# FFN input stored in a blocked per-token-tile DRAM layout, with by-token resident operands and residual added by accumulating DMA

A Trainium2 kernel in Tile, reviewed for correctness before it was run.

## The reference

~~~python
import jax, jax.numpy as jnp
from jax import lax
import numpy as np
D_MODEL = 1024
BATCH = 1
SEQ = 2048
DEPTH = 1
CHUNK = 64
D_MIX = D_MODEL
SWA_HEAD_DIM = 64
SWA_HEADS = (D_MIX // 2) // SWA_HEAD_DIM
SWA_KV_HEADS = 2
SWA_WIDTH = SWA_HEADS * SWA_HEAD_DIM
SWA_KV_WIDTH = SWA_KV_HEADS * SWA_HEAD_DIM
WINDOW = 128
WINDOW_CHUNKS = WINDOW // CHUNK
HGRN_HEAD_DIM = 128
HGRN_WIDTH = D_MIX - SWA_WIDTH
HGRN_HEADS = HGRN_WIDTH // HGRN_HEAD_DIM
IN_SIZES = (SWA_WIDTH, SWA_KV_WIDTH, SWA_KV_WIDTH,
            HGRN_WIDTH, HGRN_WIDTH, HGRN_WIDTH, HGRN_WIDTH)
D_IN = sum(IN_SIZES)
IN_SPLITS = [int(v) for v in np.cumsum(IN_SIZES)[:-1]]
MEM_LEN = 256
XATTN_HEADS = 4
XATTN_HEAD_DIM = D_MODEL // XATTN_HEADS
D_FF = ((8 * D_MODEL // 3 + 255) // 256) * 256
RMS_EPS = 1e-6
NEG_INF = -1e30
kernel_name = "hymba_swa_sink_hgrn2_xattn_layer"
def rms_norm(x, g):
    xf = x.astype(jnp.float32)
    y = xf * lax.rsqrt(jnp.mean(xf * xf, axis=-1, keepdims=True) + RMS_EPS)
    return (y * g.astype(jnp.float32)).astype(x.dtype)
def swa_with_sinks(q, k, v, sinks):
    B, T, Hq, Dh = q.shape
    Hkv = k.shape[2]
    G = Hq // Hkv
    NC = T // CHUNK
    WC = WINDOW_CHUNKS
    L = (WC + 1) * CHUNK
    qc = q.reshape(B, NC, CHUNK, Hkv, G, Dh)
    pad = ((0, 0), (WC * CHUNK, 0), (0, 0), (0, 0))
    kc = jnp.pad(k, pad).reshape(B, NC + WC, CHUNK, Hkv, Dh)
    vc = jnp.pad(v, pad).reshape(B, NC + WC, CHUNK, Hkv, Dh)
    kband = jnp.concatenate([kc[:, j:j + NC] for j in range(WC + 1)], axis=2)
    vband = jnp.concatenate([vc[:, j:j + NC] for j in range(WC + 1)], axis=2)
    band_chunk = jnp.arange(NC)[:, None] - WC + jnp.arange(WC + 1)[None, :]
    valid = jnp.repeat(band_chunk >= 0, CHUNK, axis=1)
    s = jnp.einsum('bnqhgd,bnkhd->bnhgqk', qc, kband).astype(jnp.float32) * (Dh ** -0.5)
    s = jnp.where(valid[None, :, None, None, None, :], s, NEG_INF)
    sink = jnp.broadcast_to(sinks.astype(jnp.float32).reshape(1, 1, Hkv, G, 1, 1),
                            (B, NC, Hkv, G, CHUNK, 1))
    p = jax.nn.softmax(jnp.concatenate([s, sink], axis=-1), axis=-1)[..., :L]
    o = jnp.einsum('bnhgqk,bnkhd->bnqhgd', p.astype(v.dtype), vband)
    return o.reshape(B, T, Hq * Dh)
def hgrn2(q, f_logit, i, g, lb, onorm_g):
    B, T, H, Dk = q.shape
    Dv = i.shape[-1]
    NC = T // CHUNK
    f32 = jnp.float32
    qf = jax.nn.silu(q.astype(f32)) * (Dk ** -0.5)
    lbf = lb.astype(f32)
    f = lbf + (1.0 - lbf) * jax.nn.sigmoid(f_logit.astype(f32))
    kf = 1.0 - f
    logf = jnp.log(f)
    def chunks(a):
        return a.reshape(B, NC, CHUNK, H, a.shape[-1]).transpose(0, 3, 1, 2, 4)
    qc, kc, vc, lc = chunks(qf), chunks(kf), chunks(i.astype(f32)), chunks(logf)
    b = jnp.cumsum(lc, axis=3)
    b_mid = b[:, :, :, CHUNK // 2 - 1:CHUNK // 2]
    b_last = b[:, :, :, CHUNK - 1:CHUNK]
    A = jnp.einsum('bhnqd,bhnkd->bhnqk', qc * jnp.exp(b - b_mid), kc * jnp.exp(b_mid - b))
    causal = jnp.tril(jnp.ones((CHUNK, CHUNK), dtype=bool))
    A = jnp.where(causal, A, 0.0)
    o_intra = jnp.einsum('bhnqk,bhnkv->bhnqv', A, vc)
    kv = jnp.einsum('bhnkd,bhnkv->bhndv', kc * jnp.exp(b_last - b), vc)
    decay = jnp.exp(b_last[:, :, :, 0, :])
    def step(S, inp):
        d, u = inp
        return d[..., None] * S + u, S
    S0 = jnp.zeros((B, H, Dk, Dv), f32)
    _, S_prev = lax.scan(step, S0, (jnp.moveaxis(decay, 2, 0), jnp.moveaxis(kv, 2, 0)))
    S_prev = jnp.moveaxis(S_prev, 0, 2)
    o_inter = jnp.einsum('bhnqd,bhndv->bhnqv', qc * jnp.exp(b), S_prev)
    o = (o_intra + o_inter).transpose(0, 2, 3, 1, 4).reshape(B, T, H, Dv)
    o = rms_norm(o, onorm_g) * jax.nn.silu(g.astype(f32))
    return o.reshape(B, T, H * Dv).astype(q.dtype)
def cross_attention(u, m, wq, wk, wv, wo):
    B, T, _ = u.shape
    M = m.shape[1]
    q = (u @ wq).reshape(B, T, XATTN_HEADS, XATTN_HEAD_DIM)
    k = (m @ wk).reshape(B, M, XATTN_HEADS, XATTN_HEAD_DIM)
    v = (m @ wv).reshape(B, M, XATTN_HEADS, XATTN_HEAD_DIM)
    s = jnp.einsum('bthd,bmhd->bhtm', q, k).astype(jnp.float32) * (XATTN_HEAD_DIM ** -0.5)
    p = jax.nn.softmax(s, axis=-1).astype(v.dtype)
    o = jnp.einsum('bhtm,bmhd->bthd', p, v).reshape(B, T, D_MODEL)
    return o @ wo
def setup_inputs(seed: int = 0) -> dict:
    key = jax.random.key(seed)
    ks = jax.random.split(key, 24)
    f32 = jnp.float32
    def nrm(k, shape, scale):
        return jax.random.normal(k, shape, f32) * scale
    def gain(k, shape):
        return 1.0 + 0.05 * jax.random.normal(k, shape, f32)
    return {
        "x": nrm(ks[0], (BATCH, SEQ, D_MODEL), 1.0),
        "mem": nrm(ks[1], (BATCH, MEM_LEN, D_MODEL), 1.0),
        "w_in": nrm(ks[2], (DEPTH, D_MODEL, D_IN), D_MODEL ** -0.5),
        "sinks": nrm(ks[3], (DEPTH, SWA_HEADS), 0.5),
        "hgrn_lb": nrm(ks[4], (DEPTH + 1, HGRN_WIDTH), 0.1),
        "hgrn_onorm": gain(ks[5], (DEPTH, HGRN_HEAD_DIM)),
        "w_out": nrm(ks[6], (DEPTH, D_MIX, D_MODEL), D_MIX ** -0.5),
        "g_mix_pre": gain(ks[7], (DEPTH, D_MODEL)),
        "g_mix_post": gain(ks[8], (DEPTH, D_MODEL)),
        "g_mem": gain(ks[9], (DEPTH, D_MODEL)),
        "g_x_pre": gain(ks[10], (DEPTH, D_MODEL)),
        "g_x_post": gain(ks[11], (DEPTH, D_MODEL)),
        "wq_x": nrm(ks[12], (DEPTH, D_MODEL, D_MODEL), D_MODEL ** -0.5),
        "wk_x": nrm(ks[13], (DEPTH, D_MODEL, D_MODEL), D_MODEL ** -0.5),
        "wv_x": nrm(ks[14], (DEPTH, D_MODEL, D_MODEL), D_MODEL ** -0.5),
        "wo_x": nrm(ks[15], (DEPTH, D_MODEL, D_MODEL), D_MODEL ** -0.5),
        "g_ffn_pre": gain(ks[16], (DEPTH, D_MODEL)),
        "g_ffn_post": gain(ks[17], (DEPTH, D_MODEL)),
        "w_gate": nrm(ks[18], (DEPTH, D_MODEL, D_FF), D_MODEL ** -0.5),
        "w_up": nrm(ks[19], (DEPTH, D_MODEL, D_FF), D_MODEL ** -0.5),
        "w_down": nrm(ks[20], (DEPTH, D_FF, D_MODEL), D_FF ** -0.5),
    }
def reference(x, mem, w_in, sinks, hgrn_lb, hgrn_onorm, w_out, g_mix_pre, g_mix_post,
              g_mem, g_x_pre, g_x_post, wq_x, wk_x, wv_x, wo_x, g_ffn_pre, g_ffn_post,
              w_gate, w_up, w_down):
    B, T, _ = x.shape
    lb_all = jnp.cumsum(jax.nn.softmax(hgrn_lb.astype(jnp.float32), axis=0), axis=0)
    h = x
    for l in range(DEPTH):
        u = rms_norm(h, g_mix_pre[l])
        z = u @ w_in[l]
        qa, ka, va, qh, fh, ih, gh = jnp.split(z, IN_SPLITS, axis=-1)
        ya = swa_with_sinks(qa.reshape(B, T, SWA_HEADS, SWA_HEAD_DIM),
                            ka.reshape(B, T, SWA_KV_HEADS, SWA_HEAD_DIM),
                            va.reshape(B, T, SWA_KV_HEADS, SWA_HEAD_DIM),
                            sinks[l])
        hv = HGRN_WIDTH // HGRN_HEADS
        yh = hgrn2(qh.reshape(B, T, HGRN_HEADS, HGRN_HEAD_DIM),
                   fh.reshape(B, T, HGRN_HEADS, HGRN_HEAD_DIM),
                   ih.reshape(B, T, HGRN_HEADS, hv),
                   gh.reshape(B, T, HGRN_HEADS, hv),
                   lb_all[l].reshape(HGRN_HEADS, HGRN_HEAD_DIM),
                   hgrn_onorm[l])
        y = jnp.concatenate([ya, yh.astype(ya.dtype)], axis=-1) @ w_out[l]
        h = h + rms_norm(y, g_mix_post[l])
        u = rms_norm(h, g_x_pre[l])
        m = rms_norm(mem, g_mem[l])
        y = cross_attention(u, m, wq_x[l], wk_x[l], wv_x[l], wo_x[l])
        h = h + rms_norm(y, g_x_post[l])
        u = rms_norm(h, g_ffn_pre[l])
        y = (jax.nn.silu(u @ w_gate[l]) * (u @ w_up[l])) @ w_down[l]
        h = h + rms_norm(y, g_ffn_post[l])
    return h
_drawn_inputs = setup_inputs
def setup_inputs(seed=0):
    import zlib
    import numpy as np
    out = dict(_drawn_inputs(seed))
    spreads = {}
    factors = {'sinks': 8.0, 'hgrn_lb': 5.468}
    for name, (base, spread) in spreads.items():
        noise = np.random.default_rng([zlib.crc32(name.encode()), seed]).standard_normal(out[name].shape)
        drawn = base * np.exp(spread * noise) if base else spread * noise
        out[name] = __import__('jax').numpy.asarray(drawn.astype(out[name].dtype))
    for name, factor in factors.items():
        out[name] = (out[name] * factor).astype(out[name].dtype)
    return out
~~~

## The kernel before

This version passed the check below.

Parts that the change does not touch are left out, as marked.

~~~python
import contextlib
import itertools
import numpy as np
import concourse.bacc as _bacc
import concourse.bass as bass
import concourse.tile as tile
from concourse import bass_utils, mybir
from concourse.masks import make_identity
F32 = mybir.dt.float32
F32R = mybir.dt.float32r
I32 = mybir.dt.int32
AF = mybir.ActivationFunctionType
ALU = mybir.AluOpType
AX = mybir.AxisListType
P = 128
T = 2048
D = 1024
M = 256
DIN = 2816
DFF = 2816
KT = D // P
NFF = DFF // P
NB = 2
TB = T // NB
NPB = TB // P
NT = T // P
EPS = 1e-6
BIG = 1e30
C_KA, C_VA, C_QH, C_FH, C_IH, C_GH = 512, 640, 768, 1280, 1792, 2304
def f32(ap):
    return ap.bitcast(F32)
def tc_pool(tc, name):
    return tc.tile_pool(name=name, bufs=2, space=bass.MemoryType.PSUM, reuse_waits="tile")
FOUR = {k: (k, 2) for k in "gtsh"}
MOST = dict(g=("m", 6), t=("m", 6), s=("s", 2), h=("s", 2))
class Layer:
# ... lines 37 to 41 left out
    def small(self, role, w=1):
        self._n += 1
        return self.sm.tile([P, w], F32, tag=role, name=f"{role}_{self._n}")
    def io_tile(self, tag):
        self._n += 1
        return self.io.tile([P, D], F32, tag=tag, name=f"{tag}_{self._n}", bufs=3 if tag == "x" else 2)
# ... lines 48 to 50 left out
    def bank(self, kind):
        self._n += 1
        tag, bufs = self.kinds[kind]
        return self.psum.tile([P, 512], F32, tag=tag, name=f"ps{tag}_{self._n}", bufs=bufs)
    def load(self, dst, src):
        self.nc.sync.dma_start(dst, src)
    def store(self, dst, src):
        self.nc.sync.dma_start(dst, src)
    def gain_tile(self):
        self._n += 1
        return self.gp.tile([P, D], F32, tag="g", name=f"g_{self._n}")
    def extra_tile(self):
        self._n += 1
        return self.st_pool.tile([P, D], F32, tag="extra", name=f"extra_{self._n}", bufs=1)
# ... lines 65 to 101 left out
    def raw_tile(self):
        self._n += 1
        return self.wp.tile([P, D], F32, tag="raw", name=f"raw_{self._n}", bufs=3)
    def split_tiles(self):
        self._n += 1
        hi = self.wp.tile([P, D], F32R, tag="hi", name=f"whi_{self._n}", bufs=2)
        lo = self.wp.tile([P, D], F32R, tag="lo", name=f"wlo_{self._n}", bufs=2)
        return hi, lo
    def split(self, raw, hi, lo, engine="P"):
        self.split2(raw, hi, lo, engine)
    def wcols(self, w, c0, engine="P"):
        raw = self.raw_tile()
        self.load(raw.rearrange("p (k c) -> p k c", k=KT), w[:, c0:c0 + P].rearrange("(k p) c -> p k c", p=P))
        hi, lo = self.split_tiles()
        self.split(raw, hi, lo, engine)
        return (hi.rearrange("p (k c) -> p k c", k=KT), lo.rearrange("p (k c) -> p k c", k=KT))
    def mm3(self, ps, pairs):
        nc = self.nc
        n = len(pairs)
        for i, ((ah, al), (bh, bl)) in enumerate(pairs):
            nc.tensor.matmul(ps, ah, bh, start=(i == 0), stop=False)
            nc.tensor.matmul(ps, ah, bl, start=False, stop=False)
            nc.tensor.matmul(ps, al, bh, start=False, stop=(i == n - 1))
    def run(self):
# ... lines 126 to 128 left out
        kw = dict(reuse_waits="tile")
        self.z_d = tc.dram_tile([DIN, T], F32, name="z_d")
        self.y_d = tc.dram_tile([NT, P, D], F32, name="y_d")
        self.un_d = tc.dram_tile([NPB, 2, P, 512], F32, name="un_d")
        self.h1t_d = tc.dram_tile([NT, 2, P, 512], F32, name="h1t_d")
        self.pt_d = tc.dram_tile([NT, 2, P, 512], F32, name="pt_d")
        self.h1_d = tc.dram_tile([T, D], F32, name="h1_d")
        self.h2_d = tc.dram_tile([T, D], F32, name="h2_d")
        self.qk_d = tc.dram_tile([D, D], F32, name="qk_d")
        self.vo_d = tc.dram_tile([D, D], F32, name="vo_d")
        self.u_d = tc.dram_tile([KT, P, T], F32, name="u_d")
        self.h_d = tc.dram_tile([NFF, P, T], F32, name="hid_d")
        self.y2_d = tc.dram_tile([T, D], F32, name="y2_d")
        with (
            tc.tile_pool(name="cst", bufs=1) as self.cst,
            tc.tile_pool(name="sm", bufs=3, **kw) as self.sm,
            tc.tile_pool(name="edge", bufs=1, side="right") as edge,
        ):
            self.consts()
            for pool in (self.cst, edge):
                nc.gpsimd.memset(pool.tile([P, 24], F32, name="pad"), 0.0)
            with (
                tc.tile_pool(name="gp", bufs=1, **kw) as self.gp,
                tc.tile_pool(name="big", bufs=4, **kw) as self.big,
            ):
                self.mix()
    def mix(self):
        tc, I = self.tc, self.I
        kw = dict(reuse_waits="tile")
        with contextlib.ExitStack() as left:
            def pool(name, at, **k):
                return at.enter_context(tc.tile_pool(name=name, bufs=1, **k, **kw))
            self.mc = pool("mc", left)
            self.r_x = self.cst.tile([P, NT], F32, name="r_x")
            with (
                tc.tile_pool(name="t1", bufs=3, **kw) as self.ts,
                tc.tile_pool(name="t2", bufs=3, **kw) as self.tb,
                tc.tile_pool(name="s1", bufs=2, side="right", **kw) as self.st_pool,
# ... lines 167 to 175 left out
            with tc.tile_pool(name="sw", bufs=1, side="right", **kw) as self.sw:
# ... lines 177 to 198 left out
            with tc.tile_pool(name="xp", bufs=1, side="right", **kw) as self.xp:
# ... lines 200 to 221 left out
            with (
                tc.tile_pool(name="t3", bufs=3, **kw) as self.ts,
                tc.tile_pool(name="t4", bufs=3, **kw) as self.tb,
                tc.tile_pool(name="s3", bufs=2, side="right", **kw) as self.st_pool,
# ... lines 226 to 233 left out
    def consts(self):
        nc = self.nc
        self.ident = self.cst.tile([P, P], F32, name="ident")
        make_identity(nc, self.ident)
        self.mhalf = self.cst.tile([P, 8], F32, name="mhalf")
        nc.vector.memset(self.mhalf, -0.5)
    def fold_cross(self):
        nc, ph = self.nc, self.xp
        gx = ph.tile([P, KT], F32, name="gx")
# ... lines 243 to 245 left out
        mT = [ph.tile([P, KT, M], F32R, name=f"mT{i}") for i in range(2)]
        raw_tile = self.raw_tile
        turn = itertools.count()
        def split_tiles():
# ... lines 250 to 252 left out
            return [ph.tile([P, D], F32R, tag=f"w{x}", name=f"w{x}_{self._n}") for x in ("hi", "lo")]
# ... lines 254 to 259 left out
        def projected(w):
            dst = [ph.tile([P, KT, M], F32R, tag=f"kv{i}", name=f"kv{i}_{self._n}") for i in range(2)]
# ... lines 262 to 322 left out
    def mix_consts(self):
        nc, ph = self.nc, self.mc
        I = self.I
        lb = ph.tile([P, 2, 4], F32, name="lb")
# ... lines 327 to 331 left out
        self.fa = ph.tile([P, 4], F32, name="fa")
        self.fb = ph.tile([P, 4], F32, name="fb")
        nc.vector.tensor_scalar(self.fa, t, 0.25, 0.75, ALU.mult, ALU.add)
        nc.vector.tensor_scalar(self.fb, t, -0.25, 0.25, ALU.mult, ALU.add)
        self.sink = ph.tile([P, 8], F32, name="sink")
        self.load(self.sink, I["sinks"][0:1, :].broadcast_to([P, 8]))
        self.nsink = ph.tile([P, 8], F32, name="nsink")
        nc.vector.tensor_scalar_mul(self.nsink, self.sink, -1.0)
        on = ph.tile([P, 1], F32, name="on_raw")
        self.load(on, I["hgrn_onorm"].rearrange("r p -> p r"))
        self.onorm = ph.tile([P, 1], F32, name="onorm")
        nc.vector.tensor_scalar_mul(self.onorm, on, 0.5)
        self.reset = ph.tile([P, 8, 64], F32, name="reset")
        nc.vector.memset(self.reset, 1.0)
        nc.vector.memset(self.reset[:, :, 0:1], 0.0)
        self.dl = ph.tile([P, 4, T // 64 + 1], F32, name="dl")
        nc.vector.memset(self.dl[:, :, 0:1], 0.0)
        self.G = ph.tile([P, NT, 4, 2], F32, name="G")
        self.G1 = ph.tile([P, NT, 4], F32, name="G1")
    def zero_tiles(self):
        nc, ph = self.nc, self.hg
        self.wmask = self.sw.tile([P, M], F32, name="wmask")
# ... lines 354 to 356 left out
        cm = self.io.tile([P, P], F32, tag="u", name="cm", bufs=2)
# ... lines 358 to 360 left out
        self.cmask = ph.tile([P, P], I32, name="cmask")
        nc.vector.tensor_copy(self.cmask, cm)
        self.atz = []
        for i in range(2):
            a = ph.tile([P, 4, P], F32, name=f"atz{i}")
# ... lines 366 to 368 left out
        self.W = ph.tile([P, 4, P], F32, tag="W", name="W0", bufs=2)
        nc.gpsimd.memset(self.W, 0.0)
    ORDER = [(4, 5), (0, 1), (2, 3)] + [(10 + h, 6 + h) for h in range(4)] + [(c, c + 1) for c in range(14, 22, 2)]
    def pair_tile(self):
        self._n += 1
        return self.st_pool.tile([P, 2, D], F32, tag="pair", name=f"pair_{self._n}", bufs=5)
# ... lines 375 to 393 left out
    def in_first(self):
        nc, I = self.nc, self.I
        stage = []
        def x_loads(s, tiles):
            if tiles[0] == 0:
                stage.append(self.tb.tile([P, 4, D], F32, tag="T", name=f"x0_{s}", bufs=3))
# ... lines 400 to 432 left out
        def later(i, *at):
# ... lines 434 to 436 left out
            for q in range(2):
                self.split2(raw[q, 1][:, :, i * P:(i + 1) * P], *parts(1, i, q), "P")
        for s in range(2):
            for q in range(2):
                self._n += 1
                raw[q, s] = self.pair_tile().rearrange("p a d -> p (a d)").rearrange("p (k t) -> p k t", k=4)
        for q in range(2):
            for s in range(2):
                T[key[q, s]] = self.big.tile([P, 2, 4, 512], F32R, tag="big", name=f"u0_{q}{s}")
        second = {}
        def fetch():
            for s in range(2):
                for q in range(2):
# ... lines 450 to 453 left out
                    yield
        beside = [(), (0,), (1, 2), (3,), (4,), (5,), (6,), (7,), (), (), (), ()]
        get = fetch()
        tokens = [[] for _ in range(len(self.ORDER) + 1)]
        blocks = [("s",) + self.in_block(*p, tokens[i], tokens[i + 1], beside[i + 1], get if i > 9 else (), i < 2,
                                         None if i else lambda: x_loads(0, (2, 3)))
                  for i, p in enumerate(self.ORDER)]
        plain = [b[1:4] + ([],) for b in blocks[:2]]
        blocks[:2] = ([(k, stream, out, lambda: iter(()), keep) for k, (stream, out, _, keep) in zip("qu", plain)]
                      + [("v", lambda kind: iter([None]), out, after, keep) for _, out, after, keep in plain])
        phases = self.phases([(lambda i, j, a, n: raw[i, j][:, a:a + n, :], 4, blocks, None, {})], T)
        PE, ACT, DVE, POOL = (getattr(mybir.EngineType, e) for e in ("PE", "Activation", "DVE", "Pool"))
        next(phases)
        self.turns("h", 36)
        x_loads(1, (0, 1))
        scaled(0, 0)
        b0 = first(0, "sh")
# ... lines 471 to 474 left out
        with self.queued(self.traced(POOL), self.traced(DVE)):
            next(phases)
        b1 = first(1, "gt")
        a1, v1 = self.traced(ACT), self.traced(DVE)
        next(phases)
        next(phases)
        x_loads(1, (2, 3))
        scaled(0, 2, a0, v1)
# ... lines 483 to 487 left out
        with self.queued(self.traced(PE)):
            next(phases)
        b3 = first(3, "sh")
        a3, v3 = self.traced(ACT), self.traced(DVE)
        with self.queued(self.traced(PE)):
            next(phases)
        with self.queued(a3):
            for i, b in ((1, b1), (2, b2), (3, b3)):
# ... lines 496 to 513 left out
        for s in range(2):
            u.append([])
            for q in range(2):
                self._n += 1
                t = self.big.tile([P, 2, 4, 512], F32R, tag="big", name=f"u1_{q}{s}")
# ... lines 519 to 528 left out
        S = list(stream)
# ... lines 530 to 539 left out
    def in_block(self, ca, cb, x, ahead, beside, get, plain, between):
# ... lines 541 to 552 left out
        def out(i, j, a, b):
            c0 = (ca, cb)[i] * P
            if plain:
                self._n += 1
                t = self.st_pool.tile([P, 512], F32, tag="part", name=f"zp_{self._n}", bufs=3)
# ... lines 558 to 573 left out
            else:
                self._n += 1
                t = self.st_pool.tile([P, 512], F32, tag="part", name=f"th_{self._n}", bufs=3)
# ... lines 577 to 640 left out
    def decays(self, b, h, f, e1, e2):
        nc = self.nc
        NCB = TB // 64
# ... lines 644 to 668 left out
    def swa_front(self, n, kinds):
# ... lines 670 to 675 left out
        for g in range(2):
            qd = ph.tile([P, 4, P], F32, tag="qd", name=f"qd{n}_{g}", bufs=2)
# ... lines 678 to 680 left out
            q = ph.tile([P, 4, P], F32R, tag="qs", name=f"qs{n}_{g}", bufs=2)
# ... lines 682 to 684 left out
        kr = ph.tile([P, 2, M], F32, tag="kr", name=f"kr{n}")
        kl = ph.tile([P, 2, M], F32R, tag="kl", name=f"kl{n}")
        kh = ph.tile([P, 2, M], F32R, tag="kh", name=f"kh{n}")
# ... lines 688 to 692 left out
        vr = ph.tile([P, P], F32, tag="vr", name=f"vr{n}")
# ... lines 694 to 696 left out
        vst = ph.tile([P, 2, P], F32R, tag="vst", name=f"vst{n}", bufs=3)
# ... lines 698 to 703 left out
        S = []
        for g in range(2):
            mn = self.small("w_mn", 4)
            den = self.small("w_den", 4)
            for i2 in range(2):
                s = ph.tile([P, 2, M], F32, tag="S", name=f"S{n}_{g}{i2}", bufs=6)
# ... lines 710 to 735 left out
    def swa_back(self, n, kinds, S, vs):
# ... lines 737 to 740 left out
        ys = ph.tile([P, 4, P], F32, tag="ys", name=f"ys{n}")
        for g in range(2):
            t = []
            for kb in range(nk):
# ... lines 745 to 748 left out
                th = ph.tile([P, 512], F32R, tag="pth", name=f"pth{n}_{g}{kb}", bufs=3)
                tl = ph.tile([P, 512], F32R, tag="ptl", name=f"ptl{n}_{g}{kb}", bufs=2)
# ... lines 751 to 762 left out
    def hgrn_front(self, n, kinds):
# ... lines 764 to 766 left out
        kinds = itertools.cycle(kinds)
        def get(t, c):
            self.load(t, z[c:c + 512, t0:t0 + P].rearrange("(h p) t -> p h t", p=P))
            return t
        def new(tag, bufs=1, w=P):
            return ph.tile([P, 4, w], F32, tag=tag, name=f"{tag}{n}", bufs=bufs)
# ... lines 773 to 803 left out
    def hgrn_state(self, n, kinds, kt, vt):
        nc, ph = self.nc, self.hg
        prev = self.W
        W = self.W = ph.tile([P, 4, P], F32, tag="W", name=f"W{n}", bufs=2)
# ... lines 808 to 812 left out
    def hgrn_out(self, n, kinds, q6, at, vt, W):
        nc, ph = self.nc, self.hg
        sg = ph.tile([P, 4, P], F32, tag="sg", name=f"sg{n}")
# ... lines 816 to 822 left out
        on = ph.tile([P, 4, P], F32, tag="on", name=f"on{n}")
# ... lines 824 to 832 left out
    def hgrn_last(self, n, kinds, on, sg):
# ... lines 834 to 837 left out
        nc.vector.scalar_tensor_tensor(sg, ps.rearrange("p (h t) -> p h t", h=4), self.onorm[:, 0:1], sg,
                                       ALU.mult, ALU.mult)
        self.store(self.y_d[n, :, 512:1024], sg.rearrange("p k t -> p (k t)"))
    def hgrn(self, pairs, kinds):
        f, o = {}, {}
        for n in itertools.chain(pairs, (None, None)):
# ... lines 844 to 846 left out
            if f:
                m, (q6, at, kt, vt) = f.popitem()
                o[m] = self.hgrn_out(m, kinds, q6, at, vt, self.W)
                self.hgrn_state(m, kinds, kt, vt)
            if n is not None:
                f[n] = self.hgrn_front(n, kinds)
            yield
    def swa(self, pairs, kinds):
        last = None
        for n in itertools.chain(pairs, (None,)):
            cur = None if n is None else (n, kinds(n)) + self.swa_front(n, kinds(n))
            if last is not None:
                self.swa_back(*last)
            last = cur
            yield
    STEPS = {"s": (1, 5, 6, 3, 7, 2, 4), "p": (1, 2, 8, 3), "q": (1, 2), "u": (1, 2), "v": (8, 3)}
    TAKES = {"s": (1,) * 7, "p": (2, 2, 0, 0), "q": (4, 0), "u": (2, 2), "v": (0, 0)}
    BLOCK = {1: (0, 0), 8: (0, 1), 2: (1, 0), 3: (1, 1)}
    def split2(self, raw, hi, lo, engine):
        if engine == "A":
            self.nc.scalar.activation(hi, raw, AF.Copy)
        else:
            self.nc.gpsimd.tensor_scalar(hi, raw, 1.0, 1.0, ALU.mult, ALU.mult)
        self.nc.vector.tensor_tensor(lo, raw, f32(hi), ALU.subtract)
    CHAIN = (5, 7, 6, 4)
    def resident(self, get, nk, key, dst, keep, sums):
        nc = self.nc
        halves = [(0, (nk + 1) // 2), ((nk + 1) // 2, nk)]
        def fetched(a, b):
            if key in self.BLOCK:
                return get(*self.BLOCK[key], a, b - a), None
            if sums:
                return get(key, None, a, b - a), None
            if key == 5:
                return get(0, 1, a, b - a), get(0, 0, a, b - a)
            if key == 7:
                return get(1, 1, a, b - a), get(0, 1, a, b - a)
            if key == 6:
                return keep[7][len(src)], get(0, 0, a, b - a)
            return get(1, 0, a, b - a), keep[6][len(src)]
        def split(a, b, t, o):
            if o is not None:
                nc.vector.tensor_tensor(t, t, o, ALU.add if key == 6 else ALU.subtract)
            self.split2(t, dst[:, 0, a:b], dst[:, 1, a:b], "A")
        src = []
        for a, b in halves:
            t, o = fetched(a, b)
            src.append(t)
            if key in (6, 7):
                keep[key] = src
            yield lambda a=a, b=b, t=t, o=o: split(a, b, t, o)
    def combined(self, get, nk, dst):
        nc = self.nc
        halves = [(0, (nk + 1) // 2), ((nk + 1) // 2, nk)]
        for a, b in halves:
            def put(key, t, o, op):
                with self.behind():
                    nc.vector.tensor_tensor(t, t, o, op)
                self.store(dst[self.CHAIN.index(key), :, a * 512:b * 512], t.rearrange("p k d -> p (k d)"))
            for x, y, key in (((0, 1), (0, 0), 5), ((1, 1), (0, 1), 7), (None, (0, 0), 6), (None, (1, 0), 4)):
                if x:
                    t = get(0, *x, a, b - a)
                o = get(1, *y, a, b - a)
                for _ in range(3):
                    yield
                if key == 4:
                    put(4, o, t, ALU.subtract)
                else:
                    put(key, t, o, ALU.add if key == 6 else ALU.subtract)
                yield
    @contextlib.contextmanager
    def behind(self):
        with contextlib.ExitStack() as at:
            for e in (mybir.EngineType.Activation, mybir.EngineType.DVE):
                if self.last.get(e) is not None:
                    at.enter_context(self.tc.issue_after(self.last[e]))
            yield
# ... lines 924 to 928 left out
    def streamed(self, load, nk, kind, engine=None, tiles=False, blocked=False):
# ... lines 930 to 934 left out
        for j in range(2):
            self._n += 1
            t = self.ts.tile([P, 4, 256], F32, tag="raw", name=f"sraw_{self._n}", bufs=self.raws)
# ... lines 938 to 949 left out
        if kind == "u":
            t = self.tb.tile([P, 4, 2, 4, P], F32R, tag="T", name="S_u", bufs=3)
            room += [t[:, i] for i in range(4)]
        def made(src, e):
            self._n += 1
            t = room.pop(0) if room else self.ts.tile([P, 2, 4, P], F32R, tag="S", name=f"S_{self._n}", bufs=5)
# ... lines 956 to 958 left out
        def combine(a, b, op):
            self._n += 1
            t = self.st_pool.tile([P, 4, P], F32, tag="sum", name=f"sum_{self._n}", bufs=3)[:, :nk, :]
# ... lines 962 to 988 left out
    def seven(self, S, T, nk, out, addend):
# ... lines 990 to 993 left out
        def copy(ps, i, j):
            self._n += 1
            t = self.st_pool.tile([P, 512], F32, tag="part", name=f"part_{self._n}", bufs=3)
# ... lines 997 to 1024 left out
    def eight(self, S, T, nk, out):
        for kind in "uv":
            keep = keep if kind == "v" else []
            yield from self.plain(S, T, nk, out, keep, kind)
    def plain(self, S, T, nk, out, keep, kind):
        x, y = self.bank("g"), self.bank("t")
        if kind == "q":
# ... lines 1032 to 1064 left out
    def phases(self, jobs, first, prologue=None):
# ... lines 1066 to 1079 left out
        if first:
            for i, p in enumerate(first):
# ... lines 1082 to 1085 left out
                slots[i] = ("A", uses[k][-1], i)
        def fetch(n, tile):
            def get(i, j, a, c):
                t = tile().rearrange("p (k d) -> p k d", d=512)[:, :c]
                if j is None:
                    self.load(t.rearrange("p k d -> p (k d)"), jobs[n][3][self.CHAIN.index(i), :, a * 512:(a + c) * 512])
                else:
                    jobs[n][0](t, i, j, a, c)
                return t
            return jobs[n][0] if first else get
        def lag(k):
            return 2 if k[1] in self.BLOCK or jobs[k[0]][3] is not None else 0
        def split(g):
            if pending and pending[0][0] <= g:
                _, k, f = pending.pop(0)
                f()
                left[k] -= 1
                return True
            return False
        def half(g, tile):
            if current[0] is None:
                if not queue:
                    return False
                free = min(slots, key=lambda s: s[1])
                if free[1] > g:
                    return False
                n, p, _ = k = queue.pop(0)
                slots.remove(free)
                slots.append((free[0], uses[k][-1], free[2]))
                self._n += 1
                dst = (self.big if free[0] == "A" else self.tb).tile(
                    [P, 2, 4, 512], F32R, tag="big" if free[0] == "A" else "T", name=f"T_{self._n}",
                    bufs=4 if free[0] == "A" else 3)[:, :, :jobs[n][1]]
                T[k] = dst
                left[k] = 2
                current[:] = [(k, self.resident(fetch(n, tile), jobs[n][1], p, dst, keep[n], jobs[n][3] is not None)), 0]
            k, f = current[0]
            pending.append((g + lag(k), k, next(f)))
            current[1] += 1
            if current[1] == 2:
                next(f, None)
                current[0] = None
            return True
        class Ready(dict):
            def __getitem__(_, p):
                q = next(q for q in range(g, len(steps)) if steps[q][2] == p)
                n, i, _ = steps[q]
                key = (n, p, i > len(jobs[n][2]) // 2 if p == 8 else 0)
                while left.get(key, 1):
                    if not split(len(steps)):
                        assert half(g - 1, self.row_tile), (g, key, queue[:3], slots)
                return T[key]
        blocks = [b for job in jobs for b in job[2]]
        streams, ready, made = [], [], [0]
        def stream(at):
            if at < len(blocks):
                streams.append(blocks[at][1](blocks[at][0]))
                next(streams[-1])
        def upto(count):
            while made[0] < count:
                s = next(streams[0], None)
                if s is None:
                    streams.pop(0)
                    continue
                ready.append(s)
                made[0] += 1
        if not first:
# ... lines 1153 to 1162 left out
            yield
        after = []
        g = 0
        at = 0
        self.last = {}
        fresh = False
        for _, nk, bl, _, beside in jobs:
            for i, (kind, _, out, follow, addend) in enumerate(bl):
                stream(at + 1)
                after += [f() for f in beside.get(i, ())]
                run = (self.seven(ready, Ready(), nk, out, addend) if kind == "s" else
                       self.eight(ready, Ready(), nk, out) if kind == "p" else
                       self.plain(ready, Ready(), nk, out, addend, kind))
                change = kind == "s" and i == len(bl) - 1
                for q in range(len(self.STEPS[kind])):
                    for _ in range(1 if g or not first else 3):
# ... lines 1179 to 1185 left out
                    for _ in range(1 if kind == "s" else 2):
                        for f in list(after):
                            if next(f, after) is after:
                                after.remove(f)
                        if pending and lag(pending[0][1]):
# ... lines 1191 to 1194 left out
                        if not first or g > 1:
                            half(g, self.row_tile)
                    if change or kind == "s" and fresh:
                        split(g)
                        if change and q in (0, 3, 6):
                            half(g, self.row_tile)
                    g += 1
                after.append(follow())
# ... lines 1203 to 1207 left out
    def transposed(self, y, t):
# ... lines 1209 to 1216 left out
        return tv
    def blocked(self, y, t):
        for h in range(2):
            hs = slice(h * 512, (h + 1) * 512)
            self.nc.vector.transpose(t[:, hs].rearrange("p (b k j) -> p b k j", b=4, k=4),
                                     y[:, hs].rearrange("p (k b i) -> p b k i", b=4, k=4))
        return t
    def store_blocked(self, dst, t):
        for a in range(4):
            self.store(dst[:, :, a * P:(a + 1) * P].rearrange("h (b i) s -> i (h b) s", b=4),
                       t[a * 32:(a + 1) * 32, :].rearrange("i (g s) -> i g s", g=8))
    def store_transposed(self, dst, n, tv):
        self.store(dst[:, :, n * P:(n + 1) * P].rearrange("k p t -> p k t"), tv)
    def w_out(self, t, i, j, k0, n):
        for s in range(1 if i else 2):
            d = t if i else t[64 * s:64 * s + 64]
            r = 512 + k0 * P if i else 256 * s + 64 * k0
            p = P if i else 64
            self.load(d, self.I["w_out"][r:r + p * n, j * 512:(j + 1) * 512].rearrange("(k p) d -> p k d", p=p))
    def sums(self, name, src, nk, *tiles):
        dst = self.tc.dram_tile([4, P, nk * 512], F32, name=name)
        def get(which, i, j, k0, n):
            t = tiles[which]().rearrange("p (k d) -> p k d", d=512)[:, :n]
            src(t, i, j, k0, n)
            return t
        return dst, lambda: self.combined(get, nk, dst)
    def token_sums(self, a, o, n):
        nc = self.nc
        nc.vector.tensor_tensor(a[:, 4:8], a[:, 4:8], a[:, 0:4], ALU.subtract)
        nc.vector.tensor_tensor(a[:, 0:4], a[:, 0:4], o[:, 0:4], ALU.subtract)
        yield
        nc.vector.tensor_tensor(o[:, 0:4], o[:, 0:4], a[:, 4:8], ALU.add)
        nc.vector.tensor_tensor(o[:, 4:8], o[:, 4:8], o[:, 0:4], ALU.subtract)
        for c, t in enumerate((a[:, 0:4], a[:, 4:8], o[:, 0:4], o[:, 4:8])):
            self.store(self.u0_s[c].rearrange("p (k t) -> p k t", k=4)[:, :, n * P:(n + 1) * P], t)
        yield
    def jobs(self):
        I = self.I
        def weights(src, r0, nk):
            return lambda t, i, j, k0, n: self.load(
                t, src[r0 + (i * nk + k0) * P:r0 + (i * nk + k0 + n) * P, j * 512:(j + 1) * 512]
                .rearrange("(k p) d -> p k d", p=P))
        def ffn_u(b):
            return lambda t, i, j, k0, n: self.load(
                t, self.u_d[4 * i + k0:4 * i + k0 + n, :, b * TB + j * 512:b * TB + (j + 1) * 512]
                .rearrange("k p t -> p k t"))
        def kinds(blocks, n=0, last="p"):
            return [("p" if i < n else last if i == len(blocks) - 1 else "s",) + b for i, b in enumerate(blocks)]
        def sums(name, src, nk, other=None):
            return self.sums(name, src, nk, self.extra_tile, other or self.gain_tile)
        def in_turn(*what):
            return lambda: itertools.chain.from_iterable(w() for w in what)
        qk, vo = weights(self.qk_d, 0, 4), weights(self.vo_d, 0, 4)
        down = [(weights(I["w_down"], f0 * P, nk), f0, nk) for f0, nk in ((0, 3), (6, 4), (14, 4))]
        qk_s, vo_s = sums("qk_s", qk, 4, self.row_tile), sums("vo_s", vo, 4)
        u_s = sums("u_s", ffn_u(1), 4)
        self.u0_s = self.tc.dram_tile([4, P, 4 * 512], F32, name="u0_s")
        d_s = [sums(f"d_s{c}", src, nk) for c, (src, _, nk) in enumerate(down)]
        jobs = [(self.w_out, 4, kinds([self.mixed_block(n) for n in range(0, NT, 2)], 1), self.out_sums, {1: [qk_s[1]]}),
                (qk, 4, kinds([self.score_block(n) for n in range(0, NT, 2)]), qk_s[0], {1: [vo_s[1]]}),
                (vo, 4, kinds([self.value_block(n) for n in range(0, NT, 2)]), vo_s[0], {})]
        for b in range(NB):
            beside = {2: [in_turn(*(d[1] for d in d_s))]} if b else {4: [u_s[1]]}
            jobs.append((ffn_u(b), 4, kinds([blk for f in range(0, NFF, 2) for blk in self.hidden_blocks(b, f)], 0, "s"),
                         u_s[0] if b else self.u0_s, beside))
        for c, (src, f0, nk) in enumerate(down):
            jobs.append((src, nk, kinds([self.down_block(c, f0, nk, n) for n in range(0, NT, 2)], 0, "s"), d_s[c][0], {}))
        return jobs
    def row_tile(self):
        self._n += 1
        return self.st_pool.tile([P, D], F32, tag="row", name=f"row_{self._n}", bufs=12)
    def rows_of(self, src, n):
        t = self.row_tile()
        self.load(t, src[n * P:(n + 1) * P, :])
        return t
    def tokens(self, src, n):
        return lambda kind: self.streamed(lambda t, j: self.load(
            t, src[n:n + 2, :, 512 * j:512 * j + 512].rearrange("i p c -> p i c")), 4, kind, "A", tiles=True)
    def blocks(self, src, n):
        return lambda kind: self.streamed(lambda t, j: self.load(
            t, src[n:n + 2, j].rearrange("i p c -> p i c")), 4, kind, "A", tiles=True, blocked=True)
    def mean_square(self, a, to):
        self._n += 1
        junk = self.st_pool.tile([P, 512], F32, tag="part", name=f"junk_{self._n}", bufs=3)
# ... lines 1301 to 1314 left out
    def squared(self, d, a, b, to):
# ... lines 1316 to 1320 left out
        self.mean_square(d, to)
    def add(self, d, src, n):
        self.nc.gpsimd.dma_start(d, src[n * P:(n + 1) * P, :], accum_op=ALU.add)
    def add_to(self, dst, n, t):
        self.nc.gpsimd.dma_start(dst[n * P:(n + 1) * P, :], t, accum_op=ALU.add)
    def mixed_block(self, n):
        nc = self.nc
        y, x, ss = {}, [], []
# ... lines 1329 to 1353 left out
        return self.tokens(self.y_d, n), out, after, None
    def score_block(self, n):
        nc = self.nc
        p, den = {}, {}
# ... lines 1358 to 1373 left out
        def after():
# ... lines 1375 to 1382 left out
            for i in range(2):
                self.store_blocked(self.pt_d[n + i], self.blocked(p[i], self.row_tile()))
                yield
        return self.blocks(self.h1t_d, n), out, after, None
    def value_block(self, n):
        nc = self.nc
        y, ss, u, o = {}, [], {}, {}
        def out(i, j, a, b):
            if not y:
                ss.append(self.small("q_s", 4))
            if i not in y:
                y[i] = self.row_tile()
                if n == 0 and len(y) == 1:
                    self.g_x_post = self.gain(self.I["g_x_post"])
                    self.g_ffn_pre = self.extra_tile()
                    self.load(self.g_ffn_pre, self.I["g_ffn_pre"][0:1, :].broadcast_to([P, D]))
            self.squared(y[i][:, j * 512:(j + 1) * 512], a, b, ss[0][:, 2 * i + j:2 * i + j + 1])
        def after():
            r = self.rstds(ss[0])
            s2 = self.small("q_s", 4)
            x = [self.rows_of(self.h1_d, n + i) for i in range(2)]
            for i in range(2):
                nc.vector.scalar_tensor_tensor(y[i], y[i], r[:, i:i + 1], self.g_x_post, ALU.mult, ALU.mult)
            yield
            yield
            for i in range(2):
                nc.vector.tensor_tensor(y[i], y[i], x[i], ALU.add)
                self.store((self.out if n < NT - 2 else self.h2_d)[(n + i) * P:(n + i + 1) * P, :], y[i])
                yield
            for i in range(2):
                self.mean_squares(y[i], i, s2)
                yield
            r = self.rstds(s2)
            yield
            for i in range(2):
                nc.vector.scalar_tensor_tensor(y[i], y[i], r[:, i:i + 1], self.g_ffn_pre, ALU.mult, ALU.mult)
                yield
            for i in range(2):
                u[i] = self.transposed(y[i], y[i])
                self.store_transposed(self.u_d, n + i, u[i])
                if 4 <= n < 8:
                    o[i] = self.row_tile().rearrange("p (k t) -> p k t", k=KT)
                    self.load(o[i], self.u_d[:, :, (n - 4 + i) * P:(n - 3 + i) * P].rearrange("k p t -> p k t"))
                yield
            if o:
                yield
                for i in range(2):
                    yield from self.token_sums(u[i], o[i], n - 4 + i)
        return self.blocks(self.pt_d, n), out, after, None
    def hidden_blocks(self, b, f):
        nc = self.nc
        act = {}
        def stream(w):
            return lambda kind: self.streamed(lambda t, j: self.load(
                t, w[j * 512:(j + 1) * 512, f * P:(f + 2) * P].rearrange("(k p) c -> p k c", p=P)), 4, kind, "A")
        def gate(i, j, a, c):
            if i not in act:
                act[i] = self.row_tile()
            d = act[i][:, j * 512:(j + 1) * 512]
            if c is not None:
                nc.vector.tensor_tensor(d, a, c, ALU.add)
                a = d
            nc.scalar.activation(d, a, AF.Silu)
        done = []
        def up(i, j, a, c):
            d = act[i][:, j * 512:(j + 1) * 512]
            if c is not None:
                nc.vector.tensor_tensor(c, a, c, ALU.add)
                a = c
            nc.vector.tensor_tensor(d, a, d, ALU.mult)
            done.append((i, j))
            if (i, 1 - j) in done:
                self.store(self.h_d[f + i, :, b * TB:(b + 1) * TB], act[i])
        def nothing():
            return iter(())
        return [(stream(self.I["w_gate"]), gate, nothing, None), (stream(self.I["w_up"]), up, nothing, None)]
    def down_block(self, c, f0, nk, n):
        nc = self.nc
        last = f0 + 2 * nk == NFF
        end = last and n == NT - 2
        late = last and n >= NT - 4
# ... lines 1464 to 1529 left out
NAMES = ("x", "mem", "w_in", "sinks", "hgrn_lb", "hgrn_onorm", "w_out", "g_mix_pre", "g_mix_post", "g_mem",
         "g_x_pre", "g_x_post", "wq_x", "wk_x", "wv_x", "wo_x", "g_ffn_pre", "g_ffn_post", "w_gate", "w_up",
         "w_down")
FLAT = ("x", "mem", "w_in", "w_out", "wq_x", "wk_x", "wv_x", "wo_x", "w_gate", "w_up", "w_down")
def kernel(**inputs):
# ... lines 1535 to 1539 left out
    I = {k: nc.dram_tensor(f"in_{k}_dram", v.shape, mybir.dt.from_np(v.dtype), kind="ExternalInput").ap()
         for k, v in host.items()}
    out = nc.dram_tensor("out_0_dram", (T, D), F32, kind="ExternalOutput").ap()
# ... lines 1543 to 1547 left out
~~~

## The change

The normalised FFN input `u_d` moves from a feature-major layout to `[NT, 2, P, 512]`, written by the same `blocked`/`store_blocked` pair that already serves the cross-attention operands. Resident operands for the FFN jobs are then fetched by token tile and put into feature order by the access pattern of the hi/lo split, switched on by a new `bytoken` field in each job. The residual in `value_block` is now added by an accumulating DMA instead of a row load and a VectorE add. The Winograd sums of the first token half are built from two blocked tiles read back from DRAM.

~~~diff
--- before.py
+++ after.py
@@ -135,9 +135,9 @@
         self.h1_d = tc.dram_tile([T, D], F32, name="h1_d")
         self.h2_d = tc.dram_tile([T, D], F32, name="h2_d")
         self.qk_d = tc.dram_tile([D, D], F32, name="qk_d")
         self.vo_d = tc.dram_tile([D, D], F32, name="vo_d")
-        self.u_d = tc.dram_tile([KT, P, T], F32, name="u_d")
+        self.u_d = tc.dram_tile([NT, 2, P, 512], F32, name="u_d")
         self.h_d = tc.dram_tile([NFF, P, T], F32, name="hid_d")
         self.y2_d = tc.dram_tile([T, D], F32, name="y2_d")
         with (
             tc.tile_pool(name="cst", bufs=1) as self.cst,
@@ -460,9 +460,9 @@
                   for i, p in enumerate(self.ORDER)]
         plain = [b[1:4] + ([],) for b in blocks[:2]]
         blocks[:2] = ([(k, stream, out, lambda: iter(()), keep) for k, (stream, out, _, keep) in zip("qu", plain)]
                       + [("v", lambda kind: iter([None]), out, after, keep) for _, out, after, keep in plain])
-        phases = self.phases([(lambda i, j, a, n: raw[i, j][:, a:a + n, :], 4, blocks, None, {})], T)
+        phases = self.phases([(lambda i, j, a, n: raw[i, j][:, a:a + n, :], 4, blocks, None, {}, False)], T)
         PE, ACT, DVE, POOL = (getattr(mybir.EngineType, e) for e in ("PE", "Activation", "DVE", "Pool"))
         next(phases)
         self.turns("h", 36)
         x_loads(1, (0, 1))
@@ -868,9 +868,9 @@
         else:
             self.nc.gpsimd.tensor_scalar(hi, raw, 1.0, 1.0, ALU.mult, ALU.mult)
         self.nc.vector.tensor_tensor(lo, raw, f32(hi), ALU.subtract)
     CHAIN = (5, 7, 6, 4)
-    def resident(self, get, nk, key, dst, keep, sums):
+    def resident(self, get, nk, key, dst, keep, sums, bytoken):
         nc = self.nc
         halves = [(0, (nk + 1) // 2), ((nk + 1) // 2, nk)]
         def fetched(a, b):
             if key in self.BLOCK:
@@ -886,8 +886,13 @@
             return get(1, 0, a, b - a), keep[6][len(src)]
         def split(a, b, t, o):
             if o is not None:
                 nc.vector.tensor_tensor(t, t, o, ALU.add if key == 6 else ALU.subtract)
+            if bytoken:
+                t = t.rearrange("p n (a k c) -> p k (n a) c", a=4, k=4)
+                self.split2(t, *(dst[:, e, :, a * P:b * P].rearrange("p k (m c) -> p k m c", c=32) for e in range(2)),
+                            "A")
+                return
             self.split2(t, dst[:, 0, a:b], dst[:, 1, a:b], "A")
         src = []
         for a, b in halves:
             t, o = fetched(a, b)
@@ -1117,9 +1122,10 @@
                     [P, 2, 4, 512], F32R, tag="big" if free[0] == "A" else "T", name=f"T_{self._n}",
                     bufs=4 if free[0] == "A" else 3)[:, :, :jobs[n][1]]
                 T[k] = dst
                 left[k] = 2
-                current[:] = [(k, self.resident(fetch(n, tile), jobs[n][1], p, dst, keep[n], jobs[n][3] is not None)), 0]
+                current[:] = [(k, self.resident(fetch(n, tile), jobs[n][1], p, dst, keep[n], jobs[n][3] is not None,
+                                                jobs[n][5])), 0]
             k, f = current[0]
             pending.append((g + lag(k), k, next(f)))
             current[1] += 1
             if current[1] == 2:
@@ -1165,9 +1171,9 @@
         g = 0
         at = 0
         self.last = {}
         fresh = False
-        for _, nk, bl, _, beside in jobs:
+        for _, nk, bl, _, beside, _ in jobs:
             for i, (kind, _, out, follow, addend) in enumerate(bl):
                 stream(at + 1)
                 after += [f() for f in beside.get(i, ())]
                 run = (self.seven(ready, Ready(), nk, out, addend) if kind == "s" else
@@ -1247,20 +1253,19 @@
         yield
         nc.vector.tensor_tensor(o[:, 0:4], o[:, 0:4], a[:, 4:8], ALU.add)
         nc.vector.tensor_tensor(o[:, 4:8], o[:, 4:8], o[:, 0:4], ALU.subtract)
         for c, t in enumerate((a[:, 0:4], a[:, 4:8], o[:, 0:4], o[:, 4:8])):
-            self.store(self.u0_s[c].rearrange("p (k t) -> p k t", k=4)[:, :, n * P:(n + 1) * P], t)
+            self.store(self.u0_s[c, :, n * 512:(n + 1) * 512], t.rearrange("p k t -> p (k t)"))
         yield
     def jobs(self):
         I = self.I
         def weights(src, r0, nk):
             return lambda t, i, j, k0, n: self.load(
                 t, src[r0 + (i * nk + k0) * P:r0 + (i * nk + k0 + n) * P, j * 512:(j + 1) * 512]
                 .rearrange("(k p) d -> p k d", p=P))
         def ffn_u(b):
-            return lambda t, i, j, k0, n: self.load(
-                t, self.u_d[4 * i + k0:4 * i + k0 + n, :, b * TB + j * 512:b * TB + (j + 1) * 512]
-                .rearrange("k p t -> p k t"))
+            return lambda t, i, j, n0, n: self.load(
+                t, self.u_d[b * NPB + 4 * j + n0:b * NPB + 4 * j + n0 + n, i].rearrange("n p c -> p n c"))
         def kinds(blocks, n=0, last="p"):
             return [("p" if i < n else last if i == len(blocks) - 1 else "s",) + b for i, b in enumerate(blocks)]
         def sums(name, src, nk, other=None):
             return self.sums(name, src, nk, self.extra_tile, other or self.gain_tile)
@@ -1271,17 +1276,17 @@
         qk_s, vo_s = sums("qk_s", qk, 4, self.row_tile), sums("vo_s", vo, 4)
         u_s = sums("u_s", ffn_u(1), 4)
         self.u0_s = self.tc.dram_tile([4, P, 4 * 512], F32, name="u0_s")
         d_s = [sums(f"d_s{c}", src, nk) for c, (src, _, nk) in enumerate(down)]
-        jobs = [(self.w_out, 4, kinds([self.mixed_block(n) for n in range(0, NT, 2)], 1), self.out_sums, {1: [qk_s[1]]}),
-                (qk, 4, kinds([self.score_block(n) for n in range(0, NT, 2)]), qk_s[0], {1: [vo_s[1]]}),
-                (vo, 4, kinds([self.value_block(n) for n in range(0, NT, 2)]), vo_s[0], {})]
+        jobs = [(self.w_out, 4, kinds([self.mixed_block(n) for n in range(0, NT, 2)], 1), self.out_sums, {1: [qk_s[1]]}, False),
+                (qk, 4, kinds([self.score_block(n) for n in range(0, NT, 2)]), qk_s[0], {1: [vo_s[1]]}, False),
+                (vo, 4, kinds([self.value_block(n) for n in range(0, NT, 2)]), vo_s[0], {}, False)]
         for b in range(NB):
             beside = {2: [in_turn(*(d[1] for d in d_s))]} if b else {4: [u_s[1]]}
             jobs.append((ffn_u(b), 4, kinds([blk for f in range(0, NFF, 2) for blk in self.hidden_blocks(b, f)], 0, "s"),
-                         u_s[0] if b else self.u0_s, beside))
+                         u_s[0] if b else self.u0_s, beside, True))
         for c, (src, f0, nk) in enumerate(down):
-            jobs.append((src, nk, kinds([self.down_block(c, f0, nk, n) for n in range(0, NT, 2)], 0, "s"), d_s[c][0], {}))
+            jobs.append((src, nk, kinds([self.down_block(c, f0, nk, n) for n in range(0, NT, 2)], 0, "s"), d_s[c][0], {}, False))
         return jobs
     def row_tile(self):
         self._n += 1
         return self.st_pool.tile([P, D], F32, tag="row", name=f"row_{self._n}", bufs=12)
@@ -1399,15 +1404,14 @@
             self.squared(y[i][:, j * 512:(j + 1) * 512], a, b, ss[0][:, 2 * i + j:2 * i + j + 1])
         def after():
             r = self.rstds(ss[0])
             s2 = self.small("q_s", 4)
-            x = [self.rows_of(self.h1_d, n + i) for i in range(2)]
             for i in range(2):
                 nc.vector.scalar_tensor_tensor(y[i], y[i], r[:, i:i + 1], self.g_x_post, ALU.mult, ALU.mult)
-            yield
-            yield
+                self.add(y[i], self.h1_d, n + i)
+            for _ in range(3):
+                yield
             for i in range(2):
-                nc.vector.tensor_tensor(y[i], y[i], x[i], ALU.add)
                 self.store((self.out if n < NT - 2 else self.h2_d)[(n + i) * P:(n + i + 1) * P, :], y[i])
                 yield
             for i in range(2):
                 self.mean_squares(y[i], i, s2)
@@ -1417,18 +1421,18 @@
             for i in range(2):
                 nc.vector.scalar_tensor_tensor(y[i], y[i], r[:, i:i + 1], self.g_ffn_pre, ALU.mult, ALU.mult)
                 yield
             for i in range(2):
-                u[i] = self.transposed(y[i], y[i])
-                self.store_transposed(self.u_d, n + i, u[i])
-                if 4 <= n < 8:
-                    o[i] = self.row_tile().rearrange("p (k t) -> p k t", k=KT)
-                    self.load(o[i], self.u_d[:, :, (n - 4 + i) * P:(n - 3 + i) * P].rearrange("k p t -> p k t"))
-                yield
-            if o:
-                yield
+                self.store_blocked(self.u_d[n + i], self.blocked(y[i], self.row_tile()))
+                yield
+            if 4 <= n < 8:
                 for i in range(2):
-                    yield from self.token_sums(u[i], o[i], n - 4 + i)
+                    t = [self.row_tile() for _ in range(2)]
+                    for m, r in zip((n + i, n - 4 + i), t):
+                        self.load(r.rearrange("p (h c) -> p h c", h=2), self.u_d[m].rearrange("h p c -> p h c"))
+                    for _ in range(3):
+                        yield
+                    yield from self.token_sums(*(r.rearrange("p (k t) -> p k t", k=KT) for r in t), n - 4 + i)
         return self.blocks(self.pt_d, n), out, after, None
     def hidden_blocks(self, b, f):
         nc = self.nc
         act = {}
~~~

## The check

The check is the build for the chip, then a run in the instruction-level simulator with its race detector on. The run must end, and the outputs must be finite and agree with the reference within bounds. The ways it can end:

A. it passes
B. a data race: two accesses to the same memory (SBUF, PSUM or DRAM) that nothing orders, a PSUM bank conflict among them
C. a semaphore race: a wait that different increments can meet, or an increment or clear that is not ordered with a wait and can change what the wait sees
D. deadlock or hang: instructions wait on each other for ever, whether the build finds the cycle, the simulator stops, or the run times out
E. NaN or inf turns up in an output or on the way
F. wrong values: finite, but they differ from the reference by more than the check allows
G. a read of memory that was never written or still holds another tile's data, or an access out of bounds
H. the build refuses the kernel: no space, an operand or instruction that the hardware rules do not allow, or a check of the builder such as low-precision accumulation
I. the chip stops the program with an error

## The review, before the run

**Layout.** `blocked` followed by `store_blocked` gives `u_d[n, h, p, a*128 + k*32 + j]` = token `32a + j` of tile n, feature `512h + 128k + p`. The split view `"p n (a k c) -> p k (n a) c"` lands at `dst[p, e, k, (n a c)]`, with halves 0..2 and 2..4 counting token tiles. The `(n a)` merge is legal because 512 = 4·128. `i` picks the feature half and `4 * j` the token half, so the indices are right.

**Sums.** Adding and subtracting blocked tiles is elementwise. `combined`, `u0_s[c, :, n * 512:(n + 1) * 512]` and the `a * 512` load agree on one layout. `token_sums` still gets tile n+i as `a` and tile n-4+i as `o`.

**Operand shape.** Each split operand has three free dimensions. The Trainium skill's page on DVE scalar operands and state lists three 3-D patterns for this instruction form, so it fits.

**Residual.** The multiply, the accumulating DMA and the store all name `y[i]`, so Tile orders them. `add` is an existing helper, and `h1_d` was completed two jobs earlier.

**Row slots (12).** In value block 6 the live tiles are about six `y`, two token-sum tiles, one blocked tile and two or three fetched halves. That is near 12, but by this count not above it. A slot cycle looks unlikely.

**Trace order of `u0_s`: least trusted.** Tile derives dependencies from the order in which the code issues accesses. A load issued before its store gets no wait on that store; the store waits for the load instead. The schedule therefore has to be counted.

Each `s` step advances every `after` generator once, and a block has seven steps. The yields of the new `value_block.after` are:
- three after the add, two for stores, two for mean squares, one for `rstds`, two for gains and two for blocked stores, making 12;
- then, for each `i`, three waits and two in `token_sums`.

The `u0_s` stores therefore run in call 17 for i=0 and call 22 for i=1. Before the change they ran in calls 14 and 16.

The block with n=6 has index 3. Blocks 4, 5 and 6 give it 21 calls. Call 22, which writes `u0_s[:, :, 1536:2048]`, falls in the first step of block 7. Call s0 the first step of block 6; the store is then at s0+7. Before the change it was at s0+1.

For the loads, seven resident slots are full when block 6 starts. Its keys run 1,5,6,3,7,2,4, and the final `p` block runs 1,2,8,3. Last uses are therefore key 5 at s0+1, key 6 at s0+2, key 7 at s0+4 and key 4 at s0+6. `if free[1] > g: return False` admits a slot in the step of its last use, and `half` runs once per `s` step, after the generators advance. With the queue in order of first use:
- s0+1 and s0+2: value job, key 8.
- s0+3 and s0+4: FFN job, key 1, from `u_d` tiles 0–3, already stored.
- s0+5: FFN key 5, first half, `u0_s[0, :, 0:1024]`. Tile 1 is stored by call 22 of n=4, at s0, so this is safe.
- s0+6: FFN key 5, second half, `u0_s[0, :, 1024:2048]`. Tile 2 was stored at s0+2, but tile 3 is stored only at s0+7.

The load is issued one step before the store that should feed it. It reads 512 columns of DRAM never written, which the simulator holds as NaN. These go through the split into the first FFN job's key-5 operand. There is no race, because the late store is ordered behind the load.

Key 6 at s0+7 is safe: the generators advance first, and its second half comes in that step's second call. The other `u_d` reads have slack. Tile 7 is stored in block 5, and tile 15 in FFN block 1, before `u_s` starts at block 4.

Two assumptions rest on omitted lines: that `uses` holds plain step numbers and that the queue follows first use. `half(g - 1, ...)` in `Ready` supports the first. A one-step shift would rescue the load. The fault could also be reported as NaN rather than as an unwritten read.

A 0.16, B 0.03, C 0.01, D 0.05, E 0.27, F 0.03, G 0.41, H 0.03, I 0.01

Forecast: G

## The result

The version produced NaN or inf.

~~~text
NonfiniteError: u0_s_6525 has 65536 nan elements, 50%
~~~

## The repair

A later version passed the same check. Against the failing version:

~~~diff
--- before.py
+++ after.py
@@ -1419,25 +1419,27 @@
             r = self.rstds(s2)
             yield
             for i in range(2):
                 nc.vector.scalar_tensor_tensor(y[i], y[i], r[:, i:i + 1], self.g_ffn_pre, ALU.mult, ALU.mult)
                 yield
             for i in range(2):
                 self.store_blocked(self.u_d[n + i], self.blocked(y[i], self.row_tile()))
                 yield
             if 4 <= n < 8:
+                t = {}
+                for m in (n - 4, n, n - 3, n + 1):
+                    t[m] = self.row_tile()
+                    self.load(t[m].rearrange("p (h c) -> p h c", h=2), self.u_d[m].rearrange("h p c -> p h c"))
+                    t[m] = t[m].rearrange("p (k t) -> p k t", k=KT)
+                for _ in range(2):
+                    yield
                 for i in range(2):
-                    t = [self.row_tile() for _ in range(2)]
-                    for m, r in zip((n + i, n - 4 + i), t):
-                        self.load(r.rearrange("p (h c) -> p h c", h=2), self.u_d[m].rearrange("h p c -> p h c"))
-                    for _ in range(3):
-                        yield
-                    yield from self.token_sums(*(r.rearrange("p (k t) -> p k t", k=KT) for r in t), n - 4 + i)
+                    yield from self.token_sums(t[n + i], t[n - 4 + i], n - 4 + i)
         return self.blocks(self.pt_d, n), out, after, None
     def hidden_blocks(self, b, f):
         nc = self.nc
         act = {}
         def stream(w):
             return lambda kind: self.streamed(lambda t, j: self.load(
                 t, w[j * 512:(j + 1) * 512, f * P:(f + 2) * P].rearrange("(k p) c -> p k c", p=P)), 4, kind, "A")
         def gate(i, j, a, c):
             if i not in act:
~~~

## Why

**The message.** 65536 elements at 50% means the operand checked had 131072 elements, which is 128 × 1024. That is one half-load of a resident operand: `jobs[n][3][self.CHAIN.index(i), :, a * 512:(a + c) * 512]` with `c` = 2. The NaN part is 128 × 512, exactly one token tile as written by `self.store(self.u0_s[c, :, n * 512:(n + 1) * 512], ...)`. So a load of `u0_s` found one of its two tiles stored and the other never written.

**The fault.** The addresses and layouts agree; what is wrong is the place of the stores in code order. Tile orders accesses as the code issues them, and the code is a set of generators advanced step by step. The changed tail of `value_block.after` runs this for each `i` in turn:

- `for _ in range(3):` `yield`
- `yield from self.token_sums(...)`, which stores on its second call

Twelve yields come before it. Calls 13 to 15 wait, 16 and 17 are the sums for `i` = 0, calls 18 to 20 wait again, and 21 and 22 are the sums for `i` = 1. The last `u0_s` store is therefore in call 22. Before the change it was in call 16.

The generator of `n` = 6 gets 21 calls from blocks 4, 5 and 6, at one call for each of seven steps. With s0 as the first step of block 6, call 17 (tile 2) is at s0+2 and call 22 (tile 3) at s0+7.

`half` issues the loads of the first FFN job as slots come free. By the review's count, key 5 gets its first half at s0+5 and its second, columns 1024 to 2047, at s0+6. Tile 2 is there and tile 3 is not, which gives the 50%. No wait on the missing store can exist, because the store is issued later; the store waits for the load instead.

**The repair.** It loads all four tiles together, waits two yields once, and then runs both `token_sums`. Calls 13 and 14 wait, 15 and 16 serve `i` = 0, and 17 and 18 serve `i` = 1. The stores fall at s0+1 and s0+3, ahead of the load at s0+6, so the data dependency exists and the load waits. This cures the fault rather than silencing the check. It does so by margin only: nothing in the printed part of `phases` ties a load of `u0_s` to its stores having been issued.

The decisive lines are the hoisted loads and the single shared wait. By the same count, a shared wait of three would put the last store at s0+4, and separate waits of two at s0+5. Either would be early enough, but neither was run. The order `(n - 4, n, n - 3, n + 1)` and the rearrange into `t[m]` move the same data and do not change the count. The layout change, `bytoken` and the accumulating residual all stand in the version that passed.

**Not settled.** The message names neither the key nor the half. The second half fits better. If tile 1 had been missing, the first half would have been loaded before s0, and the second one `half` call later, by s0. The repaired version stores tile 2 only at s0+1, so it would have failed too.

## On a chip

Yes: the load would take whatever HBM held in those columns, and the key-5 operand of the first FFN job would be wrong for that token tile unless those bytes happened to hold the same sums, with nothing in the program to make the load wait. This rests on the code order and on how Tile derives dependencies; what unwritten HBM holds is not known here, so the error might be finite.

## The review in hindsight

The review named the cause, the buffer and the half that fits the message best, but chose G and left E at 0.27. The step that decided the cause was the count of calls against steps: "the store is then at s0+7" against "s0+6: FFN key 5, second half". The reported 65536 elements at 50% agree with "Tile 2 was stored at s0+2, but tile 3 is stored only at s0+7".

The slip is in the last step. The review wrote that the columns are ones "which the simulator holds as NaN" and then forecast an unwritten-read report. `u0_s` is a DRAM tile of its own, made by `self.tc.dram_tile([4, P, 4 * 512], F32, name="u0_s")`, and the bytes belonged to no earlier tile. Reading it raises no refusal; it delivers the NaN fill, which the finiteness check reports at the load. Its own sentence pointed to E.

One closing was thin: the twelve `row` slots were counted only roughly, to "near 12", and closed with "looks unlikely". The repaired version holds four such tiles at once and passes, so that did not matter.

## What to carry to other kernels

Where a kernel interleaves generators, a `yield` is part of the dependency structure: a load issued before its producer's store is not ordered behind it. When a change adds waits or stages to a producer, count the call of its last store and the step of the consumer's first load again, with real numbers. Here DRAM that was not yet written showed up in the simulator as NaN when it was read, and the NaN count with its percentage gave the size of the missing piece.
